# Two-layer transformer trunk: modulated feed-forwards around an attention, RWKV and convolution mixer

A Trainium2 kernel in Tile, and a series of changes to it. Each change is traced through the code, then its result is given.

The kernel runs ffn1, mix and ffn2 for two layers on a [1024, 512] activation kept as eight SBUF tiles `h`. Large products go to the tensor engine as three float32r matmuls over high and low parts (`mm3`) into PSUM, and the vector and scalar engines normalise, gate and add residuals. The modulation vectors are computed one column at a time: `todo` lists (layer, modulation, block), the `wada` tile of each entry is loaded from `wadaT`, and `ada_dot` multiplies it by the replicated activated vector `crep` and accumulates into a column of `mod[l, i]`. `begin` computes modulations 0 and 1 of layer 0 and stores the activated vector in the DRAM tile `silu_c`, from which later phases reload it. Order comes from tracked tile dependencies, from the slot counts of each tag and from explicit `issue_after` and `add_manual_dep` edges.

## The inputs

The reference program's inputs, by name, type and shape:

~~~text
x: float32 [1, 512, 1024]
c: float32 [1, 1024]
w_ada: float32 [2, 1024, 9216]
b_ada: float32 [2, 9216]
g_ffn1: float32 [2, 1024]
w_ffn1_in: float32 [2, 1024, 5632]
w_ffn1_out: float32 [2, 2816, 1024]
g_mix: float32 [2, 1024]
w_mix_in: float32 [2, 1024, 2560]
w_mix_out: float32 [2, 1024, 1024]
att_q_gain: float32 [2, 64]
att_k_gain: float32 [2, 64]
att_sinks: float32 [2, 8]
rwkv_mu: float32 [2, 1024]
rwkv_w0: float32 [2, 256]
rwkv_w_w2: float32 [2, 64, 256]
rwkv_a0: float32 [2, 256]
rwkv_a_w2: float32 [2, 64, 256]
rwkv_g_w2: float32 [2, 128, 256]
rwkv_k_k: float32 [2, 256]
rwkv_k_a: float32 [2, 256]
rwkv_r_k: float32 [2, 4, 64]
rwkv_gn_w: float32 [2, 256]
rwkv_gn_b: float32 [2, 256]
conv_w: float32 [2, 3, 256]
g_ffn2: float32 [2, 1024]
w_ffn2_in: float32 [2, 1024, 5632]
w_ffn2_out: float32 [2, 2816, 1024]
~~~

## The kernel

This version passes the check below. Parts that the changes do not touch are left out, as marked.

~~~python
import math
from contextlib import nullcontext
import concourse.bass as bass
import concourse.tile as tile
from concourse import mybir
from concourse._compat import with_exitstack
F32 = mybir.dt.float32
F32R = mybir.dt.float32r
I32 = mybir.dt.int32
AF = mybir.ActivationFunctionType
ALU = mybir.AluOpType
AXL = mybir.AxisListType
ORDER = mybir.DependencyInfo(mybir.DependencyClass.NoSync, mybir.DependencyReason.DATA)
SYNC = mybir.DependencyInfo(mybir.DependencyClass.Sync, mybir.DependencyReason.DATA)
P = 128
D = 1024
T = 512
L = 2
KD = D // P
FF = 2816
NF = FF // P
EPS = 1e-6
GN_EPS = 64e-5
NB = T // P
CH = 64
NC = T // CH
HB = math.exp(-0.5) / 2
BASE = 16
PAD = 24
GROUPS = ((0, 12), (12, 22))
STEP = 0.65
PACE = {"rwkv": 1.1, "att": 1.0, "LT": 1.0}
LOG = False
def _columns(spec):
    cols, n = {}, 0
    for name, w in spec:
        cols[name] = (n, n + w)
        n += w
    return cols, n
PAR, NPAR = _columns((
# ... lines 41 to 44 left out
CON, NCON = _columns((
# ... lines 46 to 49 left out
def trunk_kernel(ctx, tc, ins, out, layers=L, phases=("ffn1", "mix", "ffn2")):
    nc = tc.nc
    PSUM = bass.MemoryType.PSUM
    const = ctx.enter_context(tc.tile_pool(name="const", bufs=1))
    small_ = ctx.enter_context(tc.tile_pool(name="small", bufs=2))
    hp_ = ctx.enter_context(tc.tile_pool(name="hres", bufs=1))
    wp = ctx.enter_context(tc.tile_pool(name="wp", bufs=3))
    hnp = [ctx.enter_context(tc.tile_pool(name=n, bufs=KD)) for n in ("hnp", "hnp2")]
    sp = ctx.enter_context(tc.tile_pool(name="sp", bufs=2))
    ps = ctx.enter_context(tc.tile_pool(name="ps", bufs=4, space=PSUM))
    dram = ctx.enter_context(tc.tile_pool(name="dram", bufs=1, space=bass.MemoryType.DRAM))
    tt, stt, ts = nc.vector.tensor_tensor, nc.vector.scalar_tensor_tensor, nc.vector.tensor_scalar
    act, mm = nc.scalar.activation, nc.tensor.matmul
    def E(name="e", dt=F32):
        return sp.tile([P, T], dt, name=name, tag="e", bufs=4)
    BANKS = ("mm", "r0", "r1", "x")
    turn = [0]
    def psum(shape, name, tag="x"):
        return ps.tile(shape, F32, name=name, tag=tag, bufs=2)
    def psmm(tags=("mm",)):
        turn[0] += 1
        return psum([P, T], "ps_mm", tags[turn[0] % len(tags)])
    def weave(x):
        return x.rearrange("p (b a) -> p a b", b=2)
    def paired(acc):
        return acc.rearrange("p (a b) -> p a b", b=2)
    def inorder(x, parts=1):
        return x.rearrange("p (h b a) -> p h b a", h=parts, b=2) if parts > 1 else x.rearrange("p (b a) -> p b a", b=2)
    class Woven:
        def __init__(self, pt, parts=1):
            self.parts = parts
            how = ("p (h a b) -> p h b a", {"h": parts}) if parts > 1 else ("p (a b) -> p b a", {})
            self.view = pt.rearrange(how[0], b=2, **how[1])
        def like(self, x):
            return inorder(x, self.parts)
        def pieces(self, x):
            return [(self.view, self.like(x))] if self.parts == 1 else [(self.view[:, h], self.like(x)[:, h]) for h in range(self.parts)]
    def mm3(acc, w, k, x, sl, start, stop):
        wH, wL, xH, xL = w[0][:, k], w[1][:, k], weave(x[0][:, sl]), weave(x[1][:, sl])
        acc = paired(acc)
        mm(acc, wH, xH, start=start, stop=False)
        mm(acc, wH, xL, start=False, stop=False)
        latest["large"] = mm(acc, wL, xH, start=False, stop=stop)
    latest = {}
    def queue_behind(name):
        return tc.issue_after(latest[name].ins) if name in latest else nullcontext()
    def split(hi, lo, src, behind=None):
        a, d = behind or (None, None)
        with queue_behind(a):
            nc.scalar.copy(hi, src)
        with queue_behind(d):
            return nc.vector.tensor_sub(lo, src, hi.bitcast(F32))
    ALL = slice(0, T)
    HALVES = (slice(0, T // 2), slice(T // 2, T))
    rows = (slice(0, CH), slice(CH, P))
    cT = const.tile([P, KD], F32, name="cT")
    nc.sync.dma_start(cT, ins["cT"])
    con = const.tile([P, NCON], F32, name="con")
    nc.sync.dma_start(con[:, :P], ins["con"][:, :P])
    h = []
    for i in range(KD):
        t = hp_.tile([P, T], F32, name=f"h{i}")
        nc.sync.dma_start(t, ins["xT"][i])
        h.append(t)
    par = const.tile([P, L, NPAR], F32, name="par")
    nc.sync.dma_start(par, ins["par"])
    const.tile([P, PAD], F32, name="pad")
    cact = const.tile([P, KD], F32, name="cact")
    act(cact, cT, AF.Silu)
    ones_f = sp.tile([P, P], F32, name="ones_f", tag="e", bufs=4)
    nc.vector.memset(ones_f, 1.0)
    ones_r = const.tile([P, P], F32R, name="ones_r")
# ... lines 122 to 125 left out
    for name, v in (("eps", EPS), ("eps64", 64 * EPS), ("gneps", GN_EPS), ("nhb", -HB)):
        t = const.tile([P, 1], F32, name=f"v_{name}")
        nc.vector.memset(t, v)
        vals[name] = t
    def prm(l, name):
        a, b = PAR[name]
        return par[:, l, a:b]
    def cst(name):
        a, b = CON[name]
        return con[:, a:b]
    def rep(name, n):
        a = cst(name)
        return a.unsqueeze(1).to_broadcast([P, n, a.shape[1]])
    def rep2(name, n):
        a = cst(name)
        return a.unsqueeze(1).unsqueeze(1).to_broadcast([P, 2, n, a.shape[1]])
    mod = {}
    ada_turn = [0]
    todo = [(l, i, k) for l in range(layers) for i in range(9) for k in range(KD)][2 * KD :]
    def ada_dot(out_, w, crep):
        stt(w, w, 1.0, crep, ALU.mult, ALU.mult, accum_out=out_)
    silu_c = dram.tile([P, D], F32, name="silu_c", tag="silu_c")
    def ada_crep(pool):
        c = pool.tile([P, D], F32, name="crep", tag="crep", bufs=1)
        nc.sync.dma_start(c, silu_c)
        return c
    def ada_load(w):
        nc.gpsimd.dma_start(w, ins["wadaT"][todo[0]])
        return w, todo.pop(0)
    def ada_sums(cols, crep, behind=None):
        with tc.issue_after(behind.ins) if behind else nullcontext():
            for m, (w, (l, i, k)) in enumerate(cols):
                if (l, i) not in mod:
                    mod[l, i] = const.tile([P, KD], F32, name=f"mod{l}_{i}")
                ada_dot(mod[l, i][:, k : k + 1], w, crep)
                k0 = k if m == 0 or k == 0 else k0
                if k == KD - 1 or m == len(cols) - 1:
                    v = mod[l, i][:, k0 : k + 1]
                    tt(v, v, prm(l, "b_ada")[:, i * KD + k0 : i * KD + k + 1], ALU.add)
    def ada_steps(pool, crep, n, behind=None):
        cols = []
        for _ in todo[:n]:
            ada_turn[0] += 1
            cols.append(ada_load(pool.tile([P, D], F32, name="wada", tag=("first", "third", "sum1")[ada_turn[0] % 3], bufs=1)))
        ada_sums(cols, crep, behind)
    def ada_until(pool, crep, l, i):
        while todo and todo[0] <= (l, i, KD - 1):
            ada_steps(pool, crep, 1)
    def new_ss():
        return sp.tile([P, T], F32, name="ss", tag="ss")
    def add_ss(ss, i, sl=ALL):
        if ss is None:
            return
        if i == 0:
            act(ss[:, sl], h[0][:, sl], AF.Square)
        else:
            sq = square(i, sl)
            latest["dve"] = tt(ss[:, sl], ss[:, sl], sq, ALU.add)
    def square(i, sl):
        sq = E("sq")[:, sl]
        latest["act"] = act(sq, h[i][:, sl], AF.Square)
        return sq
    def norm(l, g, ish, isc, ss):
        hn = [tuple(hnp[k // 4].tile([P, T], F32R, name=n, tag="hn") for n in ("hnH", "hnL")) for k in range(KD)]
        gm = small_.tile([P, KD], F32, name="gmod", tag="gmod")
        rstd = {}
        def scale(ks=slice(0, KD)):
            stt(gm[:, ks], mod[l, isc][:, ks], 1.0, prm(l, g)[:, ks], ALU.add, ALU.mult)
        def stats(sl, sqs):
            pt = psum([P, 2], "ps_ss")
            for b in range(2):
                cols = slice(b * P, (b + 1) * P)
                parts = [ss[:, sl][:, cols]] + [sq[:, cols] for sq in sqs]
                for n, x in enumerate(parts):
                    mm(pt[:, b : b + 1], x, ones[:, :1], start=n == 0, stop=n == len(parts) - 1)
            r = E("rstd")[:, :2]
            latest["act"] = act(r, pt, AF.Sqrt, bias=vals["eps"], scale=1.0 / D)
            latest["dve"] = nc.vector.reciprocal(r, r)
            rstd[sl.start] = r
        def spread(sl):
            r, pt = rstd[sl.start], psum([P, T // 2], "ps_rstd", "r0" if sl.start else "x")
            for b in range(2):
                mm(pt[:, b * P : (b + 1) * P], r[:, b : b + 1].to_broadcast([P, P]), cst("ident"), start=True, stop=True, is_transpose=True)
            rstd[sl.start] = pt
        def apply(sl, ks=range(KD)):
            for i in ks:
                a, b, sh = hn[i][0][:, sl], hn[i][1][:, sl], mod[l, ish][:, i : i + 1]
                t = E("hn_t")[:, : T // 2]
                stt(t, h[i][:, sl], gm[:, i : i + 1], rstd[sl.start], ALU.mult, ALU.mult)
                latest["act"] = latest["norm_act"] = act(a, t, AF.Identity, bias=sh)
                latest["dve"] = latest["norm_dve"] = stt(b, t, sh, a.bitcast(F32), ALU.add, ALU.subtract)
        return hn, scale, stats, spread, apply
    loads = []
    def load_w(src, n=KD, raw=None, pair=None, behind=None):
        w = raw or wp.tile([P, KD, P], F32, name="wraw", tag="wraw", bufs=2)
        wH, wL = pair or (wp.tile([P, KD, P], F32R, name=x, tag=x, bufs=4) for x in ("wH", "wL"))
        loads.append(nc.sync.dma_start(w[:, :n], src))
        split(wH[:, :n], wL[:, :n], w[:, :n], behind)
        return wH, wL
    def projector(srcs, hn, tags, pts=None, ahead=0, ready=(), first=("mm", "mm", "r1")):
        ws = list(ready)
        def fetch(n):
            places = {3: ("norm_act", "norm_dve"), 4: ("act", "dve")} if ready else {}
            ws.extend(load_w(s, behind=places.get(len(ws))) for s in srcs[len(ws) : n])
# ... lines 230 to 244 left out
        for n in range(n0, len(srcs)):
# ... lines 246 to 251 left out
            yield Woven(pt)
    def residual(pt, i, gate, ss, sl=ALL):
        hs = inorder(h[i][:, sl])
        done = stt(hs, Woven(pt).view, gate[:, i : i + 1], hs, ALU.mult, ALU.add)
        add_ss(ss, i, sl)
        return done
    def last_residual(pt, i, gate, ss, sl):
        residual(pt, i, gate, None, sl)
        return None if ss is None else square(i, sl)
    def ffn(l, w_in, w_pair, w_out, hn, im, ss, need, then, first, ready, coming):
        H2 = T // 2
        lo_, hi_ = HALVES
        with tc.tile_pool(name="act", bufs=1) as ap_:
            com = {n: tuple(ap_.tile([P, 4, H2], F32R, name=x, tag="com", bufs=8) for x in ("comH", "comL")) for n in ("P1", "P2", "T3", "T4")}
            n_first = 2 if first is None else 4
            tiles = (t for t in projector([w_in[l, j, g] for j in range(2 * n_first) for g in range(2)], hn, BANKS[:3], first, 1, ready) if t is not None)
            xs, waiting, done, after, second = {}, [], [None], [None], [None]
            def flush():
                for f in waiting:
                    done[0] = f()
                waiting.clear()
            def hl(w, add_to=None):
                pair = tuple(wp.tile([P, KD, P], F32R, name=x, tag=x, bufs=4) for x in ("wH", "wL"))
                parted = split(*pair, w)
                if add_to is not None:
                    with tc.issue_after(parted.ins):
                        tt(add_to, add_to, w, ALU.add)
                return pair
            def raw(src, tag=None):
                w = (ap_.tile if tag else wp.tile)([P, KD, P], F32, name=tag or "wraw", tag=tag or "wraw", bufs=1 if tag else 2)
                with tc.issue_after(after[0].ins) if after[0] else nullcontext():
                    nc.sync.dma_start(w, src)
                return w
            def plus(w, src):
                nc.gpsimd.dma_start(w, src, accum_op=ALU.add)
            def new_x(p):
                X = tuple(ap_.tile([P, 2, T], F32R, name=x, tag="act", bufs=12) for x in ("actH", "actL"))
                for i in range(2):
                    xs[2 * p + i] = tuple(x[:, i] for x in X)
                return X
            rows_, sums = [], {}
            def whole(n):
                for k in (2 * n, 2 * n + 4):
                    x = ap_.tile([P, 2, T], F32, name="x", tag="act", bufs=12)
                    for i in range(2):
                        tt(x[:, i], *(t.bitcast(F32) for t in hn[k + i]), ALU.add)
                    rows_.append(x)
            def combine(name):
# ... lines 300 to 302 left out
                q = sums["P2"] if name == "T4" else ap_.tile([P, 4, H2], F32, name="q", tag=tags[name], bufs=1)
# ... lines 304 to 326 left out
            def put(X, sl, x):
                nc.scalar.copy(X[0][:, :, sl], x)
                return tt(X[1][:, :, sl], x, X[0][:, :, sl].bitcast(F32), ALU.subtract)
            def pair_in(p):
                A = lambda g, kh: w_pair[l, p, g, kh]
                turns = ("r0", "r1") if p % 2 else ("r1", "r0")
                pD, pF, pG = (psum([P, 2, H2], n, t) for n, t in zip(("ps_d", "ps_f", "ps_g"), ("mm",) + turns))
                vD, vF, vG = (t.rearrange("p i (a b) -> p i b a", b=2) for t in (pD, pF, pG))
                flat = lambda t: t.rearrange("p i (b a) -> p i b a", b=2)
                X = new_x(p)
                half_ = lambda n: E(n).rearrange("p (i t) -> p i t", i=2)
                S = raw(A(1, 0), ("sum0", "sum1")[p % 2])
                plus(S, A(1, 1))
                with tc.issue_after(second[0].ins) if second[0] else nullcontext():
                    first_sum = hl(S)
                prod(pF, first_sum, P1, True)
                up = half_("up")
                nc.scalar.copy(flat(up), vF)
                a11 = raw(A(0, 0), "first")
                prod(pD, hl(a11, S), B11, True)
                s1 = half_("s1")
                copied = nc.scalar.copy(flat(s1), vD)
                flush()
                prod(pD, hl(S), P2, False)
                s2 = half_("s2")
                second[0] = nc.scalar.copy(flat(s2), vD)
                a12 = raw(A(0, 1))
                prod(pG, hl(a12, S), B21, True)
                gate = half_("gate")
                tt(flat(gate), vG, flat(s1), ALU.add)
                act(gate, gate, AF.Silu)
                S3 = raw(A(0, 0), "third")
                plus(S3, A(1, 0))
                prod(pD, hl(S3), T3, False)
                tt(flat(up), vD, flat(up), ALU.add)
                with tc.issue_after(copied.ins):
                    last = hl(S)
                prod(pF, last, B22, False)
                tt(flat(s2), vF, flat(s2), ALU.add)
                act(s2, s2, AF.Silu)
                tt(up, s2, up, ALU.mult)
                put(X, hi_, up)
                def rest():
                    prod(pD, hl(raw(A(1, 1))), T4, False)
                    tt(flat(gate), vD, flat(gate), ALU.mult)
                    return put(X, lo_, gate)
                waiting.append(rest)
            turn_ = [0]
            def pieces(i, g, j0, j1):
                n = (j1 - j0) // 2
                for k0 in (j0, j0 + n):
                    turn_[0] += 1
                    w = None
                    if g and (turn_[0] - 2 * KD - 1) % 6 > 1:
                        w = ap_.tile([P, KD, P], F32, name="wraw", tag="com", bufs=8)
                    elif not g and i < 7 and turn_[0] % 3 == 0:
                        w = ap_.tile([P, KD, P], F32, name="wraw", tag="sum0", bufs=1)
                    yield k0, n, load_w(w_out[l, i, :, k0 : k0 + n], n, w)
            when = {8 * (n_first == 4) + m: n for m, n in ((1, 0), (3, 1), (4, "P1"), (5, "P2"), (6, "T3"), (7, "T4"))}
            beside = lambda m: m in when and (combine if type(when[m]) is str else whole)(when[m])
            crep = ada_crep(ap_) if n_first == 4 else None
            for g, (j0, j1) in enumerate(GROUPS):
                for p in range(j0 // 2, j1 // 2):
                    if p < n_first:
                        X = new_x(p)
                        for j in (2 * p, 2 * p + 1):
# ... lines 393 to 395 left out
                            s = E("silu")
                            act(pg.like(s), pg.view, AF.Silu)
                            for seen, part in pu.pieces(s):
                                stt(part, part, -1.0, seen, ALU.mult, ALU.mult)
                            nc.scalar.copy(xs[j][0], s)
                            behind = tt(xs[j][1], s, xs[j][0].bitcast(F32), ALU.subtract)
                            beside(2 * j + 1)
                            if n_first == 4:
                                ada_steps(ap_, crep, (0, 0, 4, 4, 0, 0, 0, 0)[j], behind)
                    else:
                        after[0] = None if g or p > n_first + 1 else loads[-2]
                        pair_in(p)
                        after[0] = None
                flush()
                if g and ss is not None:
                    act(E("none")[:, :1], xs[j1 - 1][0][:, :1].bitcast(F32), AF.Sqrt, bias=vals["eps"], scale=0.0)
                if todo and not crep:
                    with tc.issue_after(loads[-1].ins):
                        crep = ada_crep(ap_)
                if g == 0:
                    cg = small_.tile([P, KD], F32, name="cg", tag="cg")
                    if n_first == 4:
                        ada_until(ap_, crep, l, im + 2)
                k1 = 0
                for i in range(KD - 2 * g):
                    if i < 7 - g:
                        many = 3 * (i < 6) if not g else (2, 3, 3, 3, 3, 2)[i] if n_first == 4 else (3, 3, 3, 2, 2, 2)[i]
                        ada_steps(ap_, crep, many, done[0])
                    if g == 0:
                        k0, k1 = k1, KD if not todo or todo[0] > (l, im + 2, KD) else todo[0][2]
                        if k1 > k0:
                            ts(cg[:, k0:k1], mod[l, im + 2][:, k0:k1], -0.5, -0.5, ALU.mult, ALU.add)
                    pt = psmm(BANKS[:3])
                    for k0_, n, w in pieces(i, g, j0, j1):
                        for k in range(n):
                            mm3(pt, w, k, xs[k0_ + k], ALL, k0_ + k == j0, k0_ + k == j1 - 1)
                    done[0] = residual(pt, i, cg, ss if g else None)
            n = (j1 - j0) // 2
            last = {}
            for i in (6, 7):
                for j in (j0, j0 + n):
                    pair = tuple(ap_.tile([P, KD, P], F32R, name=x, tag="com", bufs=8) for x in ("wH", "wL"))
                    last[i, j] = load_w(w_out[l, i, :, j : j + n], n, None, pair)
            raws, nxt = [], []
            for w, t in zip(coming, ("first", "third", "sum1")):
                raws.append(ap_.tile([P, KD, P], F32, name="wraw", tag=t, bufs=1))
                loads.append(nc.sync.dma_start(raws[-1], w))
            def next_weights(n):
                for w in raws[len(nxt) : n]:
                    nxt.append(tuple(wp.tile([P, KD, P], F32R, name=x, tag=x, bufs=4) for x in ("wH", "wL")))
                    split(*nxt[-1], w, ("act", "dve"))
            ada_until(ap_, crep, *need)
            stats, spread, apply = then()
            sqs = []
            for sl in HALVES:
                for i in (6, 7):
# ... lines 452 to 461 left out
                    if i == 6:
                        residual(pt, i, cg, ss, sl)
                        if sl is HALVES[0]:
                            next_weights(1)
# ... lines 466 to 471 left out
    def mix(l, hn, ss, mp, then, ready):
        wi, wo1, wo2 = ins["wmi"], ins["wmo1"], ins["wmo2"]
        def small(name, w, bufs=2):
            return mp.tile([P, w], F32, name=name, tag=name, bufs=bufs)
        def pair(name):
            pool = hnp[name in ("y4", "y5", "yr")]
            return tuple(pool.tile([P, T], F32R, name=name + n, tag="hn") for n in "HL")
        def S(q, name, shape=(P, T)):
            return mp.tile(list(shape), F32, name=f"{name}{q}", tag=f"s{q}", bufs=8)
        def U(q, name, shape):
            return mp.tile(shape, F32, name=f"{name}{q}", tag=f"u{q}", bufs=4)
        def EQ(q, name):
            return mp.tile([P, T], F32, name=name, tag=f"e{q}", bufs=2)
        def EA(name):
            return mp.tile([P, T], F32, name=name, tag="ea", bufs=3)
        def A(name):
            return mp.tile([P, T], F32, name=name, tag="att", bufs=2)
        def headsum(src, name, tag="x"):
            pt = psum([P, T], name, tag)
            mm(pt, cst("bones"), src, start=True, stop=True)
            return pt
        chunks = lambda t: t.rearrange("p (c t) -> p c t", t=CH)
        blocks = lambda t: t.rearrange("p (b c) -> p b c", c=P)
        lw = mp.tile([P, 2 * P], F32, name="lw", tag="lw")
        nc.sync.dma_start(lw, ins["lora"][l])
        mu, cwp = prm(l, "mu"), prm(l, "cw")
        cm = small_.tile([P, KD], F32, name="cm", tag="cg")
# ... lines 499 to 502 left out
        def shifted(pt, j, z):
            act(pt.like(z), pt.view, AF.Copy, scale=got["om"][:, j : j + 1])
            w = T // (2 * pt.parts)
            for b in range(2 * pt.parts):
                later = z[:, b * w + 1 : min(b * w + w + 1, T)]
                seen = pt.view[:, b] if pt.parts == 1 else pt.view[:, b // 2, b % 2]
                stt(later, seen[:, : later.shape[1]], mu[:, j : j + 1], later, ALU.mult, ALU.add)
            return z
        lead = [None]
        def pe(*args, **kw):
            m = mm(*args, **kw)
            if lead[0] is not None:
                tc.add_manual_dep(m.ins, lead[0].ins.name, ORDER, reason="a step stands behind the large products before it")
                lead[0] = None
            return m
        def turn_(pt, x):
            for b in range(NB):
                pe(pt[:, b], x[:, b * P : (b + 1) * P], cst("ident"), start=True, stop=True, is_transpose=True)
# ... lines 521 to 537 left out
        def spread_heads(r, pts):
            for i, pt in enumerate(pts):
                for b in range(NB):
                    pe(pt[:, b * P : (b + 1) * P], r[:, i, b].rearrange("p g z -> p (g z)"), cst("ident"), start=True, stop=True, is_transpose=True)
            return pts
        def products():
            tiles = projector([wi[l, n] for n in range(20)], hn, ("mm",), ahead=1, ready=ready, first=("mm", "r1", "r1"))
            def tile_():
                pt = None
                while pt is None:
                    pt = next(tiles)
                    if pt is None:
                        yield
                return pt
            def large():
                lead[0] = latest["large"]
# ... lines 554 to 580 left out
            V = blocks(A("V"))
            nc.scalar.copy(V, pv)
            qr = mp.tile([P, 4, T], F32, name="qr", tag="qr")
# ... lines 584 to 616 left out
            got.update(kt=kt, V=V, qr=qr, rq=rq)
            done.add("att")
            for q in range(2):
                r_[q] = shifted((yield from tile_()), 0 + q, S(q, "r"))
            done.add("r")
            for q in range(2):
                v_[q] = shifted((yield from tile_()), 4 + q, S(q, "v"))
            done.add("v")
            gd = shifted((yield from tile_()), 7, mp.tile([P, T], F32, name="gd", tag="gd"))
            act(gd, gd, AF.Tanh, scale=0.5)
# ... lines 627 to 629 left out
            for q in range(2):
# ... lines 631 to 636 left out
                cv = mp.tile([P, T], F32, name="conv_y", tag="cv", bufs=1) if q == 0 else EA("conv_y")
# ... lines 638 to 641 left out
                tt(pt.like(cv), pt.view, pt.like(cv), ALU.mult)
                yc.append(cv)
            xs = [pair(f"y{k}") for k in range(6)]
            for k in (4, 5):
                split(*xs[k], yc[k - 4])
            done.add("in")
            begun = [(load_w(wo1[l, i, :, :6], 6), psmm()) for i in range(2)]
            for i in range(2):
                for k in (4, 5):
                    mm3(begun[i][1], begun[i][0], k, xs[k], ALL, k == 4, False)
                    yield
            while "ya" not in done:
                yield "stuck"
            for k in range(4):
                split(*xs[k], qr[:, k])
            got["xs"] = xs
            ws = [w for w, _ in begun]
            for i in range(KD - 2):
                if i:
                    ws.append(load_w(wo1[l, i + 1, :, :6], 6) if i + 1 < KD - 2 else load_w(wo1[l, 6]))
                w, pt = ws[i], begun[i][1] if i < 2 else psmm()
                for k in (4, 5, 0, 1, 2, 3)[2 * (i < 2) :]:
                    mm3(pt, w, k, xs[k], ALL, k == 4, k == 3)
                    yield
                added = residual(pt, i, cm, None)
                if i == 0:
                    assert "o" in done
                    cols = []
                    crep = mp.tile([P, 2, D], F32, name="crep", tag="qr")[:, 0]
                    nc.gpsimd.dma_start(crep, silu_c)
                if i in (0, 2):
                    cols += [ada_load(U(1, "wada", [P, D])) for _ in range(2 if i else 4)]
                if 2 <= i < 5:
                    ada_sums(cols[:2], crep, added)
                    del cols[:2]
            last = [(6, ws[6], psmm()), (7, load_w(wo1[l, 7]), psmm())]
            got["last"] = last
            for i, w, pt in last:
                for k in range(6):
                    mm3(pt[:, : T // 2], w, k, xs[k], HALVES[0], k == 0, False)
                    if k % 2:
                        yield
        def inverse():
            LT = got["LT"]
            NM = CH // BASE
            square = lambda t: t[:, : BASE * BASE].rearrange("p (t u) -> p t u", u=BASE)
            G, V_ = square(EQ(0, "G")), square(EQ(1, "inv"))
            NE, PM = 2 * NB, BASE * (CH + 1)
            PE_ = 2 * NM * PM
            dl = dram.tile([2 * NE * PE_], F32, name="dl", tag="dl", bufs=2)
            for q in range(2):
                own = dl[q * NE * PE_ : (q + 1) * NE * PE_].rearrange("(n x) -> n x", x=PE_)
                for c in range(2):
                    part = own[:, c * NM * PM :][:, : CH * CH].rearrange("n (p j) -> p n j", j=CH)
                    nc.gpsimd.dma_start(part, LT[q][rows[c]].rearrange("p e b t -> p (e b) t"))
            corner = dl.rearrange("(g y) -> g y", y=PM)[:, : BASE * CH].rearrange("g (r j) -> g r j", j=CH)
            nc.gpsimd.dma_start(G, corner[:, :, :BASE])
            nc.gpsimd.memset(V_, 0.0)
            nc.gpsimd.memset(V_.rearrange("p t u -> p (t u)")[:, :: BASE + 1], 1.0)
            yield 0, 12.0
            for s in range(BASE - 1):
                n = BASE - 1 - s
                t = mp.tile([P, BASE * BASE // 4], F32, name="elim", tag="elim", bufs=2)[:, : n * (s + 1)].rearrange("p (t u) -> p t u", u=s + 1)
# ... lines 705 to 708 left out
            C = EQ(0, "C").rearrange("p (q n u) -> p q n u", q=4, u=BASE)
            di = dram.tile([2 * NE, 2 * NM * BASE, BASE], F32, name="di", tag="di", bufs=2)
            nc.gpsimd.dma_start(di.rearrange("n (m t) u -> (n m) t u", t=BASE), V_)
            nc.gpsimd.dma_start(C[:, :2].rearrange("p q n u -> p (q n) u"), di.rearrange("n p u -> p n u"))
            C_ = [C[:, q] for q in range(2)]
            yield 0, 12.5
            T_, TT = ([S(q, n, (P, 2, NB, CH)) for q in range(2)] for n in ("T", "TT"))
# ... lines 716 to 721 left out
            yield 0, 3.0
            done.add("T")
        def rwkv():
            lo, omka = got["lo"], got["omka"]
            cw = [slice(q * P, (q + 1) * P) for q in range(2)]
            R = ("r0", "r1")
# ... lines 728 to 730 left out
            def both():
                turn[0] ^= 1
                return (0, 1) if turn[0] else (1, 0)
            def banks(name):
                return [psum([P, T], name, R[q]) for q in range(2)]
            def sums(src, name, qs, tags=R):
                pt = [psum([P, T], name, t) for t in tags]
                for q in qs:
                    pe(pt[q], cst("bones"), src[q], start=True, stop=True)
                return pt
# ... lines 741 to 768 left out
            AR = [U(q, "AR", [P, 2, NC, CH]) for q in range(2)]
# ... lines 770 to 781 left out
            B_, K_ = ([U(q, n, [P, 2, NB, 2, CH]) for q in range(2)] for n in "BK")
# ... lines 783 to 797 left out
            def quarters(name, n=1, w=CH):
                return [[psum([P, n, NB, w], name, R[q]) for _ in range(2)] for q in range(2)]
            def gathered(pts, j):
                return [(slice(0, P), 0, pts[0][:, j])] + [(rows[c], 1, pts[1][rows[1 - c], j]) for c in range(2)]
            def invert():
                T_, TT = got["T"], got["TT"]
                X = [S(q, "X", (P, 2, NB, CH)) for q in range(2)]
                def each(q, pts, j, lhs, rhs):
                    for b, e, c in corners:
                        pe(pts[q][e][rows[c ^ e], j, b], lhs[q][rows[c], e, b], rhs[q][rows[c], e, b], start=True, stop=True)
# ... lines 808 to 828 left out
            LT = [B[:, :, :, 0] for B in B_]
# ... lines 830 to 836 left out
            AX = [U(q, "AX", [P, 2, NB, 2, CH]) for q in range(2)]
# ... lines 838 to 889 left out
            TT = got["TT"]
# ... lines 891 to 901 left out
            GT, N, RT = ([chunks(S(q, n)) for q in range(2)] for n in ("GT", "N", "RT"))
# ... lines 903 to 912 left out
            for q in qs:
                for c, pg in enumerate(pts[q]):
                    tt(GT[q][:, c::2], pg[:, 0], rep("i64", NB), ALU.add)
                    tt(N[q][:, c::2], pg[:, 1], pc[q][:, c::2].unsqueeze(2).to_broadcast([P, NB, CH]), ALU.mult)
# ... lines 917 to 928 left out
            for q in qs:
                nc.vector.tensor_copy(St[q][:, 1], N[q][:, 0])
            for q in qs:
                for c, po in enumerate(pts[q]):
                    tt(RT[q][:, c::2], po[:, 0], AR[q][:, 1, c::2], ALU.add)
                    nc.scalar.copy(chunks(y[q])[:, c::2], po[:, 1])
            done.add("o")
            yield 3.0, 1.2
            for c in range(1, NC - 1):
                qs = both()
                pt = [psum([P, CH], "ps_s", R[q]) for q in range(2)]
                for q in qs:
                    for e in range(2):
# ... lines 942 to 956 left out
            gw = mp.tile([P, 2 * P], F32, name="gw", tag="lw")
            nc.sync.dma_start(gw, ins["gw2"][l])
            act(small("root", 1), sq[qs[1]][:, :1], AF.Sqrt, bias=vals["eps"], scale=0.0)
            yield 1.8, 3.2
# ... lines 961 to 974 left out
        def attention():
            kt, V, qr, rq = got["kt"], got["V"], got["qr"], got["rq"]
            snk = prm(l, "sinks").rearrange("p (i g) -> p g i", g=2)
            def scores(b):
                qs = slice(b * P, (b + 1) * P)
                both = [mp.tile([P, 4, P], F32, name="Sc", tag="Sc", bufs=2) for _ in range(2)]
# ... lines 981 to 1014 left out
            def together(m, other, kind=ORDER):
                if other is not None:
                    tc.add_manual_dep(m.ins, other.ins.name, kind, reason="both groups run together")
# ... lines 1018 to 1052 left out
        while more or live:
            for n in [n for n in waiting if n in done]:
                live[n], ready_[n] = waiting.pop(n)(), clock
            n = min(live, key=ready_.get, default=None)
            if n and (ready_[n] <= clock or stuck or not more):
# ... lines 1058 to 1108 left out
    def normed(n, ss):
        l, p = seq[n]
        g, im = what[p]
        return norm(l, g, im, im + 1, ss)
    def begin(pool):
        hn = [tuple(hnp[k // 4].tile([P, T], F32R, name=n, tag="hn") for n in ("hnH", "hnL")) for k in range(KD)]
        g1 = prm(0, "g1")
        bsh, bsc = (prm(0, "b_ada")[:, i * KD : (i + 1) * KD] for i in range(2))
        col = {n: pool.tile([P, KD], F32, name=n, tag=n) for n in ("sc", "sh", "gb", "gm0", "sh0")}
        stt(col["gb"], bsc, 1.0, g1, ALU.add, ALU.mult)
        wa, wf, ws = {}, [], []
        def fetch(m):
            for n in (0, 2):
                w = pool.tile([P, 2, D], F32, name="wada", tag="wada", bufs=8)
                nc.sync.dma_start(w, ins["wa0"][m, :, n : n + 2])
                wa[m, n], wa[m, n + 1] = w[:, 0], w[:, 1]
        def fetch_w():
            j, g = divmod(len(wf), 2)
            w = pool.tile([P, KD, P], F32, name="wfirst", tag="wfirst", bufs=4)
            nc.sync.dma_start(w, ins["w1i"][0, j, g])
            wf.append(w)
        def split_w(n):
            pair = tuple(wp.tile([P, KD, P], F32R, name=x, tag=x, bufs=4) for x in ("wH", "wL"))
            split(*pair, wf[n])
            ws.append(pair)
        def scales(m):
            for n in range(2):
                k = slice(2 * m + n, 2 * m + n + 1)
                ada_dot(col["sc"][:, k], wa[m, n], crep)
                stt(col["gm0"][:, k], col["sc"][:, k], g1[:, k], col["gb"][:, k], ALU.mult, ALU.add)
        def shifts(m):
            k0, k1 = (slice(2 * m + n, 2 * m + n + 1) for n in range(2))
            ada_dot(col["sh"][:, k0], wa[m, 2], crep)
            tt(col["sh0"][:, k0], col["sh"][:, k0], bsh[:, k0], ALU.add)
            pt = psum([P, 1], "ps_ada")
# ... lines 1144 to 1146 left out
        def normed(k):
            z = E("z")
            tt(z, h[k], rstd, ALU.mult)
            x = E("hn_t")
            act(x, z, AF.Identity, bias=col["sh0"][:, k : k + 1], scale=col["gm0"][:, k : k + 1])
            split(*hn[k], x)
        pw = psum([P, T], "ps_warm", "r1")
        wide = ones_r.unsqueeze(1).to_broadcast([P, 4, P])
        def warm(n):
            for _ in range(n):
                mm(pw.rearrange("p (a b) -> p a b", b=P), ones_r, wide, start=True, stop=True)
        warm(3)
        crep = pool.tile([P, D], F32, name="crep", tag="crep")
        for hf in range(2):
            pt = psum([P, 4, P], "ps_crep")
            for k in range(4):
                mm(pt[:, k], cT[:, 4 * hf + k : 4 * hf + k + 1].to_broadcast([P, P]), cst("ident"), start=True, stop=True)
            act(crep[:, hf * 512 : hf * 512 + 512], pt.rearrange("p k n -> p (k n)"), AF.Silu)
        nc.gpsimd.dma_start(silu_c, crep)
        fetch(0)
        fetch_w()
        fetch_w()
        fetch(1)
        fetch_w()
        fetch_w()
        fetch(2)
        fetch(3)
        nc.sync.dma_start(con[:, P:], ins["con"][:, P:])
        warm(20)
        ss = new_ss()
# ... lines 1177 to 1182 left out
        r = pool.tile([P, NB], F32, name="rstd_t", tag="rstd_t")
# ... lines 1184 to 1197 left out
        for m in range(4):
# ... lines 1199 to 1201 left out
            elif m == 3:
                groups = [(n, 6 + k) for n in range(4) for k in range(2)]
            for g, (n, k) in enumerate(groups):
                mm3(pts[n], ws[n], k, hn[k], ALL, k == 0, k == KD - 1)
                if m < 3 and g == 1:
# ... lines 1207 to 1214 left out
    with tc.tile_pool(name="first", bufs=1) as fp:
        hn, first = begin(fp)
    ready = ()
    for n, (l, p) in enumerate(seq):
        im = what[p][1]
        coming = ()
        if n + 1 < len(seq):
            l1, p1 = seq[n + 1]
            coming = [ins["wmi"][l1, t] if p1 == "mix" else ins[p1.replace("ffn", "w") + "i"][l1, t // 2, t % 2] for t in range(3)]
        nss = new_ss() if n + 1 < len(seq) else None
        nxt = []
        def then():
            if nss is None:
                return [lambda *_: None] * 3
            nhn, scale, *steps = normed(n + 1, nss)
            nxt.append(nhn)
            scale()
            return steps
        if p == "mix":
            with tc.tile_pool(name="mix", bufs=1) as mp:
                ready = mix(l, hn, nss, mp, then, ready) or ()
        else:
            w, need = ("w1", (l, 6)) if p == "ffn1" else ("w2", (l + 1, 1))
            ready = ffn(l, ins[w + "i"], ins[w + "p"], ins[w + "o"], hn, im, nss, need, then, first, ready, coming)
        first = None
        hn = nxt[0] if nxt else None
    for i in range(KD):
        nc.sync.dma_start(out[i], h[i])
def lay_out(i):
    import numpy as np
    a = {}
    c = np.ascontiguousarray
    a["xT"] = c(i["x"][0].T).reshape(KD, P, T)
    a["cT"] = c(i["c"].reshape(KD, P).T)
    wT = i["w_ada"].reshape(L, D, 9, KD, P).transpose(0, 2, 3, 4, 1)
    a["wadaT"] = c(wT)
    last = i["w_ada"][0, :, :D].reshape(KD, P, 4, 2, P)[:, :, :, 1].transpose(2, 1, 0, 3).reshape(4, P, D)
    a["wa0"] = c(np.stack([wT[0, 1, ::2], wT[0, 1, 1::2], wT[0, 0, ::2], last], axis=2))
    for n, w in (("w1", "w_ffn1_in"), ("w2", "w_ffn2_in")):
        a[n + "i"] = c(i[w].reshape(L, KD, P, 2, NF, P)[:, :, :, :, :8].transpose(0, 4, 3, 2, 1, 5))
        wp = i[w].reshape(L, 2, 4, P, 2, NF // 2, 2, P).transpose(0, 5, 4, 1, 3, 6, 2, 7)
        a[n + "p"] = c(wp.reshape(L, NF // 2, 2, 2, P, KD, P))
    for n, w in (("w1o", "w_ffn1_out"), ("w2o", "w_ffn2_out")):
        a[n] = c(i[w].reshape(L, NF, P, KD, P).transpose(0, 3, 2, 1, 4))
    pairs = np.concatenate([np.r_[g * CH : (g + 1) * CH] for t in range(4) for g in (t, 4 + t)])
    rw = lambda j: np.r_[768 + j * P : 768 + (j + 1) * P]
    cv = lambda j: np.r_[1792 + j * P : 1792 + (j + 1) * P]
    order = [rw(j) for j in (6, 2, 3)] + [np.r_[512:768], pairs] + [rw(j) for j in (0, 1, 4, 5, 7)]
    order += [cv(j) for j in (2, 4, 0, 3, 5, 1)]
    wm = i["w_mix_in"][:, :, np.concatenate(order)]
    a["wmi"] = c(wm.reshape(L, KD, P, 20, P).transpose(0, 3, 2, 1, 4))
    wo = i["w_mix_out"]
    w1 = wo[:, np.concatenate([pairs, np.r_[768:1024], np.r_[512:768]])]
    a["wmo1"] = c(w1.reshape(L, KD, P, KD, P).transpose(0, 3, 2, 1, 4))
    w2 = wo[:, 512:768, : 6 * P].reshape(L, 2, P, 2, 3, P)
    a["wmo2"] = c(w2.transpose(0, 3, 2, 4, 1, 5).reshape(L, 2, P, 6, P))
    a["lora"] = c(np.concatenate([i["rwkv_w_w2"], i["rwkv_a_w2"]], axis=1))
    a["gw2"] = c(i["rwkv_g_w2"])
    def cols(v, n):
        return v.reshape(L, n, P).transpose(2, 0, 1)
    def twice(v):
        return np.concatenate([v, v], axis=1).T[:, :, None]
    sinks = i["att_sinks"][:, [0, 4, 1, 5, 2, 6, 3, 7]]
    a["par"] = c(np.concatenate([
        cols(i["b_ada"], 72), cols(i["g_ffn1"], 8), cols(i["g_mix"], 8), cols(i["g_ffn2"], 8),
        twice(i["att_q_gain"]), twice(i["att_k_gain"]), np.broadcast_to(sinks[None], (P, L, 8)),
        cols(i["rwkv_mu"], 8), cols(i["rwkv_w0"], 2), cols(i["rwkv_a0"], 2), cols(i["rwkv_k_k"], 2),
        cols(i["rwkv_k_a"], 2), cols(i["rwkv_r_k"].reshape(L, 256), 2), cols(i["rwkv_gn_w"], 2),
        cols(i["rwkv_gn_b"], 2), cols(i["conv_w"].reshape(L, 768), 6),
    ], axis=2))
    r, s = np.arange(P)[:, None], np.arange(P)[None, :]
    u, v = r % CH, np.arange(CH)[None, :]
    def lower(k, u, v):
        return (u >> (k + 1) == v >> (k + 1)) & ((u >> k) & 1 == 1) & ((v >> k) & 1 == 0)
    con = [r == s, r // CH == s // CH, r // CH == np.arange(32)[None, :], (r == s) - (r // CH == s // CH) / CH, u < v, u <= v]
    con += [u // BASE == v // BASE, lower(4, u, v), lower(5, u, v)]
    con += [u == v, r <= s, r > s, s <= r]
    a["con"] = c(np.concatenate([np.asarray(x, np.float32) for x in con], axis=1))
    return a
def kernel(**inputs):
    import numpy as np
    import concourse.bacc as bacc
    from concourse.bass_utils import run_bass_kernel_spmd
    arrays = {"in_" + k: v for k, v in lay_out({k: np.asarray(v) for k, v in inputs.items()}).items()}
    nc = bacc.Bacc("TRN2", target_bir_lowering=False, num_devices=1)
    ins = {k[3:]: nc.dram_tensor(k, v.shape, mybir.dt.from_np(v.dtype), kind="ExternalInput").ap() for k, v in arrays.items()}
    out = nc.dram_tensor("out", (KD, P, T), F32, kind="ExternalOutput").ap()
# ... lines 1302 to 1306 left out
~~~

## The check

Each version is built for the chip and then run in the instruction-level simulator with its race detector on. The run must end, and the outputs must be finite and agree with the reference within bounds. A version can fail by a data race (a PSUM bank conflict among them), a semaphore race, a deadlock, NaN or inf, wrong values, a read of memory that it has not written, or a refusal by the build. The simulator fills memory that was never written with NaN and refuses most reads of bytes that still belong to an earlier tile. Tile gives a tile its slot at its first write; tiles of one tag take their slots in the order in which the code first writes them, while other ready work may be reordered; a deadlock over slots is found when the kernel is built.

## Change 1, to the kernel above

~~~diff
--- before.py
+++ after.py
@@ -664,14 +664,14 @@
                     mm3(pt, w, k, xs[k], ALL, k == 4, k == 3)
                     yield
                 added = residual(pt, i, cm, None)
-                if i == 0:
+                if i == 1:
                     assert "o" in done
                     cols = []
                     crep = mp.tile([P, 2, D], F32, name="crep", tag="qr")[:, 0]
                     nc.gpsimd.dma_start(crep, silu_c)
-                if i in (0, 2):
-                    cols += [ada_load(U(1, "wada", [P, D])) for _ in range(2 if i else 4)]
-                if 2 <= i < 5:
+                if i in (1, 4):
+                    cols = [ada_load(U(1, "wada", [P, D])) for _ in range(4 if i == 1 else 2)]
+                if i > 2:
                     ada_sums(cols[:2], crep, added)
                     del cols[:2]
             last = [(6, ws[6], psmm()), (7, load_w(wo1[l, 7]), psmm())]
~~~

The change moves mix's `crep` load and first four `wada` loads from `i == 0` to `i == 1`, the other two to `i == 4`, assigns `cols` afresh each time, and runs `ada_sums` when `i > 2`. Two things are to be checked: whether every column that `ada_load` pops from `todo` passes through `ada_sums`, and whether the `wada` tiles of tag `u1` find free slots where they are loaded.

`todo` starts at (0, 2, 0), and the first `ffn` pops 8 + 18 + 16 = 42 columns, so mix begins at (0, 7, 2). At `i == 1` `cols` receives blocks 2 to 5. At `i == 3` `ada_sums(cols[:2], crep, added)` writes columns 2 and 3, and `del cols[:2]` leaves 4 and 5. At `i == 4` the assignment to `cols` binds a new list holding only 6 and 7, which are summed at once; at `i == 5` the list is empty. Blocks 4 and 5 were popped and loaded, but `ada_dot` never receives them.

Tag `u1` has `bufs=4`. The loads at `i == 4` need two released slots; the first two tiles have theirs released by their dots at `i == 3`, which stand ahead of the loads, so the slots hold.

Modulation 7 is the scale of ffn2's `norm`. Its `scale` defaults to `ks=slice(0, KD)`, so the `stt` into `gm` reads all eight columns of `mod[0, 7]`. Columns 4 and 5 of that `const` tile were never written, and this read reaches them.

Verdict: it reads memory that it has not written, or goes out of bounds.

Result: the version read memory that it had not written, or went out of bounds.

~~~text
RuntimeError: Attempt to read data for sbuf tensor mod0_7_3363 (id: 466) accessed memory that's partially uninitialized
~~~

## Change 2, to the kernel above

~~~diff
--- before.py
+++ after.py
@@ -664,14 +664,14 @@
                     mm3(pt, w, k, xs[k], ALL, k == 4, k == 3)
                     yield
                 added = residual(pt, i, cm, None)
-                if i == 0:
+                if i == 1:
                     assert "o" in done
                     cols = []
                     crep = mp.tile([P, 2, D], F32, name="crep", tag="qr")[:, 0]
                     nc.gpsimd.dma_start(crep, silu_c)
-                if i in (0, 2):
-                    cols += [ada_load(U(1, "wada", [P, D])) for _ in range(2 if i else 4)]
-                if 2 <= i < 5:
+                if i in (1, 4):
+                    cols += [ada_load(U(1, "wada", [P, D])) for _ in range(4 if i == 1 else 2)]
+                if i > 2:
                     ada_sums(cols[:2], crep, added)
                     del cols[:2]
             last = [(6, ws[6], psmm()), (7, load_w(wo1[l, 7]), psmm())]
~~~

The change moves mix's `crep` load and first four `wada` loads from `i == 0` to `i == 1`, the other two to `i == 4`, and runs `ada_sums` when `i > 2`. Two things are to be checked: whether the last two `wada` tiles get `u1` slots released by work ahead of them, and whether `ada_sums` takes each column popped from `todo` exactly once by `i == 5`.

`U(1, "wada", [P, D])` draws on tag `u1`, which has `bufs=4`. The four loads at `i == 1` still follow `assert "o" in done`, one trip later in the code. At `i == 3` `ada_sums(cols[:2], crep, added)` runs `ada_dot` on the first two tiles, and `del cols[:2]` drops them. The two loads at `i == 4` come after those dots, so the slots they take are freed by work ahead of them. `crep` asks for tag `qr` after `split(*xs[k], qr[:, k])`, which stands before the loop.

Layer 0 reaches mix after 8 + 18 + 16 = 42 pops, at (0, 7, 2). Six more in mix and 33 in each of the next two `ffn` calls bring layer 1 to (1, 7, 2). Blocks 2 to 5 are popped at `i == 1`; 2 and 3 are summed at `i == 3`. At `i == 4` the `+=` appends 6 and 7 behind 4 and 5, and 4 and 5 are summed. At `i == 5` 6 and 7 follow. Each call adds `b_ada` from `k0` to `k`, exactly its two columns. With 0 and 1 from ffn1, `mod[l, 7]` has all eight columns, each once.

Verdict: it passes the check.

Result: the version passed the check.

## Change 3, to the kernel above

~~~diff
--- before.py
+++ after.py
@@ -401,7 +401,7 @@
                             behind = tt(xs[j][1], s, xs[j][0].bitcast(F32), ALU.subtract)
                             beside(2 * j + 1)
                             if n_first == 4:
-                                ada_steps(ap_, crep, (0, 0, 4, 4, 0, 0, 0, 0)[j], behind)
+                                ada_steps(ap_, crep, (0, 0, 4, 4, 0, 3, 0, 0)[j], behind)
                     else:
                         after[0] = None if g or p > n_first + 1 else loads[-2]
                         pair_in(p)
@@ -663,17 +663,7 @@
                 for k in (4, 5, 0, 1, 2, 3)[2 * (i < 2) :]:
                     mm3(pt, w, k, xs[k], ALL, k == 4, k == 3)
                     yield
-                added = residual(pt, i, cm, None)
-                if i == 0:
-                    assert "o" in done
-                    cols = []
-                    crep = mp.tile([P, 2, D], F32, name="crep", tag="qr")[:, 0]
-                    nc.gpsimd.dma_start(crep, silu_c)
-                if i in (0, 2):
-                    cols += [ada_load(U(1, "wada", [P, D])) for _ in range(2 if i else 4)]
-                if 2 <= i < 5:
-                    ada_sums(cols[:2], crep, added)
-                    del cols[:2]
+                residual(pt, i, cm, None)
             last = [(6, ws[6], psmm()), (7, load_w(wo1[l, 7]), psmm())]
             got["last"] = last
             for i, w, pt in last:
@@ -1234,7 +1224,7 @@
             with tc.tile_pool(name="mix", bufs=1) as mp:
                 ready = mix(l, hn, nss, mp, then, ready) or ()
         else:
-            w, need = ("w1", (l, 6)) if p == "ffn1" else ("w2", (l + 1, 1))
+            w, need = ("w1", (l, 7)) if p == "ffn1" else ("w2", (l + 1, 1))
             ready = ffn(l, ins[w + "i"], ins[w + "p"], ins[w + "o"], hn, im, nss, need, then, first, ready, coming)
         first = None
         hn = nxt[0] if nxt else None
~~~

The change removes mix's modulation loads and sums, adds three `ada_steps` columns at `j == 5` of the first `ffn`, and raises ffn1's `need` to `(l, 7)`. Two things are to be checked: whether any `wada` tile of `ada_until` gets its slot after `raws` take `first`, `third` and `sum1`, and whether `mod[l, 7]` is complete before ffn2's `norm` reads it.

The first `ffn` pops 4 + 4 + 3 + 18 + 16 = 45 columns, through (0, 7, 4). `raws` then takes the single slot of `first`, `third` and `sum1`, and `ada_until(ap_, crep, *need)` adds three tiles, turns 46 to 48, one per tag. Layer 1's ffn1 stands at (1, 7, 2) there and adds six, two per tag. These tiles do wait for later code: `split(*nxt[-1], w, ("act", "dve"))` must read the raw first. That split needs the raw's DMA, a `wH`/`wL` pair and a place behind `latest["act"]` and `latest["dve"]`, which belong to the residual sums or to mix's `norm`, on modulations 3 and 4. No part of it needs modulation 7, so it proceeds while the `wada` load waits. A tag's second tile waits only for the first one's `ada_dot`, so no circle forms.

`ada_until` repeats while `todo[0] <= (l, i, KD - 1)` and stops at (l, 8, 0); each one-column call adds its own `b_ada`. `mod[l, 7]` then has eight written columns, in code that precedes mix, and the tracked dependency holds `scale` behind them.

Verdict: it passes the check.

Result: the version passed the check.
